# Two-layer modulated network: gated feed-forwards, windowed attention, gated recurrence

A Trainium2 kernel in raw Bass, and a series of changes to it. Each change is traced through the code, then its result is given.

The kernel runs `DEPTH` layers over 640 tokens held in `x`, each with two gated feed-forwards around a mixer of attention and a recurrent state. The sync engine streams weight strips into `w_raw`; the scalar and GpSimd engines split them into `w_hi` and `w_lo`, and the tensor engine multiplies in three passes into two PSUM pair buffers that the vector and scalar engines empty. Modulation vectors come from jobs whose weights are loaded into `ada_w` in three parts, accumulated by the vector engine into `ada_acc` and summed over partitions by the tensor engine into `m1`. The first job takes another path: matmuls straight from the three-slot `ada_w0`, which shares the memory of `ada_acc` and `ada_w`. Order between engines comes from hand-written semaphore counts, such as `ada_step` for accumulations, `ada_in` for landed parts, `strip_done` for finished strips and `x_upd` for updates of `x`.

## The inputs

The reference program's inputs, by name, type and shape:

~~~text
x_prompt: float32 [1, 128, 1024]
x_sample: float32 [1, 512, 1024]
cache_k: float32 [1, 2, 128, 8, 64]
cache_v: float32 [1, 2, 128, 8, 64]
state_C: float32 [1, 2, 2, 4, 128, 128]
state_n: float32 [1, 2, 2, 4, 128]
state_m: float32 [1, 2, 2, 4]
c: float32 [1, 1024]
c_ctx: float32 [1024]
w_ada: float32 [2, 1024, 9216]
b_ada: float32 [2, 9216]
g_norm: float32 [2, 3, 1024]
w_up1: float32 [2, 1024, 5632]
w_dn1: float32 [2, 2816, 1024]
w_in: float32 [2, 1024, 5648]
b_gates: float32 [2, 16]
g_qn: float32 [2, 64]
g_kn: float32 [2, 64]
rpb: float32 [2, 8, 15, 31]
g_hn: float32 [2, 512]
w_pa: float32 [2, 512, 1024]
w_pb: float32 [2, 512, 1024]
w_o: float32 [2, 1024, 1024]
w_up2: float32 [2, 1024, 5632]
w_dn2: float32 [2, 2816, 1024]
~~~

## The kernel

This version passes the check below. Parts that the changes do not touch are left out, as marked.

~~~python
from contextlib import ExitStack
import concourse.bass as bass
from concourse import mybir
F32 = mybir.dt.float32
F32R = mybir.dt.float32r
ACT = mybir.ActivationFunctionType
ALU = mybir.AluOpType
AX_X = mybir.AxisListType.X
P = 128
D_MODEL = 1024
KT = D_MODEL // P
DEPTH = 2
GRID_W = 64
NLAT = 512
NCTX = 128
NTOK = NLAT + NCTX
ROWS = NLAT // GRID_W
H_A, HD_A = 8, 64
H_B, HD_B = 4, 128
D_FF = 2816
N_MOD = 9
EPS = 1e-6
# ... lines 23 to 25 left out
CH = NTOK // P
LCH = NLAT // P
FF_PARTS = (8, 8, 6)
assert sum(FF_PARTS) * P == D_FF
VW = HD_B + 1
ROWP = 36
FROW = 64
QB_KEY = (0, 64, 192, 256)
QB_KIND = (0, 1, 1, 2)
WIN = 256
NUNIT = H_A * CH
C_ID, C_BO, C_ON, C_ROT, C_MASK, C_RESET = 0, 128, 256, 384, 512, 768
C_EPS = C_RESET + NTOK
C_ONE = C_EPS + 1
N_CONST = C_ONE + 1
P_GQK, P_GHN, P_BG, P_M0 = 0, 2, 6, 7
N_PAR = 8
ROW_STEPS, ROW_ABS, ROW_M = 18, 1, 8
NUM_FWD, NUM_BWD = 9, 10
NUM_STEPS = H_B * (NUM_FWD + NUM_BWD)
JOBS = N_MOD // 3
JOB_W = 3 * D_MODEL
JOB_PARTS = JOB_W // 1024
JOB_T = JOB_W // P
FFN_PAIRS = D_FF // P + 3 * KT // 2
INA_PAIRS, INB_PAIRS, OB_PAIRS, Y_PAIRS, O_PAIRS = 6, 6, 2, 2 * KT, KT // 2
MIX_PAIRS = INA_PAIRS + INB_PAIRS + OB_PAIRS + Y_PAIRS + O_PAIRS
PAIRS = 2 * FFN_PAIRS + MIX_PAIRS
SPLITS = (PAIRS + 1, PAIRS)
BUF = PAIRS // 2
X_UPD = 2 * 3 * KT + KT
X_IN = 16
H_TILES = 4 * KT
def build(nc, io):
    with ExitStack() as ctx:
        def sb(name, shape, dt=F32):
            return ctx.enter_context(nc.sbuf_tensor(name, shape, dt))
        def sem(name):
            return ctx.enter_context(nc.semaphore(name))
# ... lines 65 to 82 left out
        eps = const[:, C_EPS:C_EPS + 1]
        def area(at, *shape):
            n = 1
            for s in shape:
                n *= s
            a = pool[:, at:at + n]
            if len(shape) == 2:
                return a.rearrange("p (a b) -> p a b", b=shape[1])
            if len(shape) == 3:
                return a.rearrange("p (a b c) -> p a b c", b=shape[1], c=shape[2])
            return a
        hx, sq, rstd = area(0, 2, NTOK), area(2 * NTOK, 2, NTOK), area(4 * NTOK, NTOK)
        sg, gt, ssum = area(5 * NTOK, 2, NTOK), area(7 * NTOK, 2, NTOK), area(9 * NTOK, NTOK)
        ada_acc, ada_w = area(6400, 2, JOB_W), area(6400 + 2 * JOB_W, JOB_PARTS, 1024)
        ada_w0 = area(6400, 3, JOB_W)
        qkv = area(0, 12, NTOK)
        att = area(8 * NTOK, CH, H_A * HD_A)
        v_tok = area(7680, 8, 512)
        cache_v, cache_k = area(11776, 512), area(12288, 4, P)
        bias = area(12800, 6, 384)
        s_neg, p_att, p_t = area(15104, 2, 384), area(15872, 2, 384), area(16640, 2, 384)
        qsq, qrs = area(15104, 2, NTOK), area(16384, 1024)
        wt, st, hnum = area(5120, NTOK), area(5760, NTOK), area(6400, CH, VW)
        c_out = area(7045, 2, VW)
# ... lines 107 to 129 left out
        bank = [ctx.enter_context(nc.psum_tensor(f"pair{b}", [P, 3, 512], F32)) for b in range(2)]
        m1 = ctx.enter_context(nc.psum_tensor("m1", [P, 512], F32))
        m2 = ctx.enter_context(nc.psum_tensor("m2", [P, 512], F32))
        pa, pb = bank
        def piece1(b):
            return bank[b][:, 0:2, 0:T1]
        def piece2(b):
            return bank[b][:, 2, :].rearrange("p (a b) -> p a b", b=T2)
        def by_column(ap):
            return ap.rearrange("p (c r) -> p r c", r=ROWS)
        def by_row(ap):
            return ap.rearrange("p (r c) -> p r c", c=GRID_W)
        const_in = sem("const_in")
        par_in = sem("par_in")
        x_upd = sem("x_upd")
        landed = [sem("landed0"), sem("landed1")]
        raw_free = [sem("raw_free0"), sem("raw_free1")]
        hi_ready = [sem("hi_ready0"), sem("hi_ready1")]
        lo_ready = [sem("lo_ready0"), sem("lo_ready1")]
        strip_done = [sem("strip_done0"), sem("strip_done1")]
        taken = [sem("taken0"), sem("taken1")]
        cond_ready = sem("cond_ready")
        first_in = [sem(f"first_in{j}") for j in range(3 * JOB_PARTS)]
        ada_in = [sem(f"ada_in{j}") for j in range(JOB_PARTS)]
        first_used = sem("first_used")
        ada_step = sem("ada_step")
        acc_zeroed, ada_summed, mods = sem("acc_zeroed"), sem("ada_summed"), sem("mods")
        sq_ready, ssum_step, ms_done = sem("sq_ready"), sem("ssum_step"), sem("ms_done")
        ln_done, rstd_ready = sem("ln_done"), sem("rstd_ready")
        h_scaled, h_hi_ready, h_lo_ready = (sem(s) for s in ("h_scaled", "h_hi_ready", "h_lo_ready"))
        cache_in = sem("cache_in")
        silu_done, g_hi_ready, g_lo_ready = (sem(s) for s in ("silu_done", "g_hi_ready", "g_lo_ready"))
        gate_taken = sem("gate_taken")
        qsq_ready, qss_done, qln_done, qrs_ready, qk_normed = (sem(s) for s in ("qsq_ready", "qss_done", "qln_done", "qrs_ready", "qk_normed"))
        vt_done, vt_taken = sem("vt_done"), sem("vt_taken")
        bias_in = [sem("bias_in0"), sem("bias_in1")]
        s_done, s_taken, p_ready, pt_done, pt_taken = (sem(s) for s in ("s_done", "s_taken", "p_ready", "pt_done", "pt_taken"))
        pv_done, rinv_ready, att_ready = sem("pv_done"), sem("rinv_ready"), sem("att_ready")
        at_done, at_hi, at_lo = sem("at_done"), sem("at_hi"), sem("at_lo")
        kv_out, rope_in = sem("kv_out"), sem("rope_in")
        gq = sem("gq")
        rot_done, rope_step = sem("rot_done"), sem("rope_step")
        kt_done, kt_taken, va_done, va_taken, ones_set = (sem(s) for s in ("kt_done", "kt_taken", "va_done", "va_taken", "ones_set"))
# ... lines 173 to 184 left out
        INA = FFN_PAIRS
        INB = INA + INA_PAIRS
        OB = INB + INB_PAIRS
        YS = OB + OB_PAIRS
        OS = YS + Y_PAIRS
        F2 = OS + O_PAIRS
        def fills(l, pair):
            return l * BUF + pair // 2 + 1
        def filled(l, pair):
            return l * PAIRS + pair + 2
        def ada_steps(l, j):
            return l * (JOBS * KT) + (j + 1) * KT
        def row_of(n):
            return 32 * (n % 2) + n // 2
        def steps_before(l, n):
            return l * NUM_STEPS + (n // 2) * (NUM_FWD + NUM_BWD) + (n % 2) * NUM_FWD
        def at_views(dst, c):
            src = pa[:, c % 2, :]
            if c == LCH:
                return src.rearrange("p (f t) -> p f t", f=4), dst[:, 0:4, NLAT:NTOK]
            w = GRID_W // LCH
            return (src.rearrange("p (f c r) -> p f c r", f=4, r=ROWS),
                    dst[:, 0:4, 0:NLAT].rearrange("p f (r c) -> p f c r", r=ROWS)[:, :, c * w:(c + 1) * w, :])
        settled = sem("settled")
        def settle(eng):
            eng.sem_inc(settled, 1)
        block = ctx.enter_context(nc.Block())
        @block.sync
        def _(sp):
            for s in range(2):
                sp.sem_inc(raw_free[s], 1)
            def load(s, l, use, src):
                sp.wait_ge(raw_free[s], l * SPLITS[s] + use + 1)
                sp.dma_start(w_raw[:, s, 0:src.shape[-1]], src).then_inc(landed[s], 16)
            def stream(l, pairs, use, src):
                with sp.Fori(0, pairs) as i:
                    for s in range(2):
                        load(s, l, use[s] + i, src[l, bass.ds(i * 2 + s, 1), :, :].rearrange("a p n -> p (a n)"))
            def ada(n, at):
                for j in range(JOB_PARTS):
                    sp.wait_ge(ada_step, n * JOB_PARTS + (j + 1))
                    sp.dma_start(ada_w[:, j:j + 1, :], io["w_ada"][bass.ds(at, 1), :, j * 1024:(j + 1) * 1024]
                                 .rearrange("a p n -> p a n")).then_inc(ada_in[j], 16)
            def ffn(l, use, up, dn, dn_last, jobs):
                for f, n in enumerate(FF_PARTS):
                    first = sum(FF_PARTS[:f])
                    part, before = up[:, 2 * first:2 * (first + n)], [u + first + 4 * f for u in use]
                    if f < len(jobs):
                        with sp.Fori(0, KT) as i:
                            for s in range(2):
                                load(s, l, before[s] + i, part[l, bass.ds(i * 2 + s, 1), :, :]
                                     .rearrange("a p n -> p (a n)"))
                            ada(i + ada_steps(l, jobs[f]), i + (l * (JOBS * KT) + jobs[f] * KT))
                    else:
                        stream(l, n, before, part)
                    src = dn[:, f * KT:(f + 1) * KT] if f < 2 else dn_last
                    stream(l, KT // 2, [u + first + n + 4 * f for u in use], src)
            for k in range(KT):
                for j in range(JOB_PARTS):
                    if k >= 3:
                        sp.wait_ge(first_used, (k - 3) * JOB_PARTS + (j + 1))
                    cols = slice(j * 1024, (j + 1) * 1024)
                    sp.dma_start(ada_w0[:, k % 3, cols], io["w_ada"][(DEPTH * JOBS - 1) * KT + k, :, cols]
                                 ).then_inc(first_in[k % 3 * JOB_PARTS + j], 16)
            with sp.Fori(0, DEPTH) as l:
                ffn(l, (0, 0), io["up1"], io["dn1a"], io["dn1b"], (0, 1))
                stream(l, INA_PAIRS, (INA, INA), io["w_in"][:, 0:12])
                load(0, l, INB, io["wg"][bass.ds(l, 1)].rearrange("a p n -> p (a n)"))
                for s in range(2):
                    load(s, l, INB + 1 - s, io["w_in"][bass.ds(l, 1), 12 + s].rearrange("a p n -> p (a n)"))
                sp.wait_ge(h_lo_ready, l * H_TILES + KT + 1)
                sp.wait_ge(mods, l * (3 * JOBS) + 9)
                for h in range(H_A):
                    if h >= 2:
                        sp.wait_ge(s_taken, l * NUNIT + (h - 1) * CH)
                    sp.dma_start(bias[:, 3 * (h % 2):3 * (h % 2) + 3, :],
                                 io["bias"][bass.ds(l, 1), h].rearrange("a p k n -> p (a k) n")
# ... lines 262 to 267 left out
                with sp.Fori(0, KT) as d:
                    for s in range(2):
                        load(s, l, d * 2 + (YS + 1 - s),
                             io["w_in"][l, bass.ds(d * 2 + 28 + s, 1), :, :].rearrange("a p n -> p (a n)"))
                    for s in range(2):
                        load(s, l, d * 2 + (YS + 2 - s),
                             io["w_pab"][l, bass.ds(d * 2 + s, 1), :, :].rearrange("a p n -> p (a n)"))
                stream(l, O_PAIRS, (OS + 1, OS), io["w_o"])
                sp.wait_ge(ht_lo, (l + 1) * CH)
                settle(sp)
                ffn(l, (F2 + 1, F2), io["up2"], io["dn2a"], io["dn2b"], (2,))
            sp.wait_ge(x_upd, X_IN + DEPTH * X_UPD)
            sp.dma_start(io["y"], x[:]).then_inc(out_done, 16)
            sp.wait_ge(out_done, 16)
            sp.wait_ge(kv_out, DEPTH * 32)
            sp.wait_ge(cout_out, DEPTH * 8 * 16)
            sp.wait_ge(m_out, DEPTH * 32)
        @block.gpsimd
        def _(po):
            def split_lo(s, l, n):
                po.wait_ge(hi_ready[s], l * SPLITS[s] + n + 1)
                nc.gpsimd.tensor_tensor(w_lo[:, s, :], w_raw[:, s, :], w_hi[:, s, :].bitcast(F32),
                                        ALU.subtract).then_inc(lo_ready[s], 1)
                po.wait_ge(lo_ready[s], l * SPLITS[s] + n + 1)
                po.sem_inc(raw_free[s], 1)
            with po.Fori(0, DEPTH) as l:
                with po.Fori(0, INB) as i:
                    for s in range(2):
                        split_lo(s, l, i)
                split_lo(0, l, INB)
                po.wait_ge(qk_normed, (l + 1) * 8)
                settle(po)
                po.dma_start(io["new_k"][bass.ds(l, 1)].rearrange("a p f t -> p (a f) t"),
                             qkv[:, 4:8, NLAT:NTOK]).then_inc(kv_out, 16)
                po.wait_ge(taken[1], fills(l, INB - 1) + 1)
                settle(po)
                po.dma_start(io["new_v"][bass.ds(l, 1)].rearrange("a p f t -> p (a f) t"),
                             qkv[:, 8:12, NLAT:NTOK]).then_inc(kv_out, 16)
                for s in range(2):
                    split_lo(s, l, INB + 1 - s)
                po.wait_ge(at_done, (l + 1) * CH)
                settle(po)
                po.dma_start(pool[:, 10260:10260 + NTOK + NLAT], io["rope"]).then_inc(rope_in, 16)
                with po.Fori(1, INB_PAIRS) as i:
                    for s in range(2):
                        split_lo(s, l, i + INB + 1 - s)
                for s in range(2):
                    split_lo(s, l, OB + 1 - s)
                po.wait_ge(row_step, l * ROW_STEPS + ROW_M)
                settle(po)
                po.dma_start(io["new_m"][bass.ds(l, 1), 0].rearrange("a h o -> (a h) o"),
                             row_m[0:H_B, NTOK - 1:NTOK]).then_inc(m_out, 16)
                po.dma_start(io["new_m"][bass.ds(l, 1), 1].rearrange("a h o -> (a h) o"),
                             row_m[32:32 + H_B, NLAT:NLAT + 1]).then_inc(m_out, 16)
                for n in range(2 * H_B):
                    if n < 2:
                        po.wait_ge(cols_done, (l + 1) * 2)
                        po.wait_ge(row_step, (l + 1) * ROW_STEPS)
                    else:
                        po.wait_ge(inter_done, l * 8 + n - 1)
                    settle(po)
                    po.dma_start(c_seq[n % 2][:, 0:1, :], io["state_c"][bass.ds(l, 1), :, n, :]
                                 .rearrange("a p n -> p a n")).then_inc(c_in[n % 2], 16)
                    if n >= 1:
                        po.wait_ge(cout_ready, l * 8 + n)
                        settle(po)
                        po.dma_start(io["new_c"][bass.ds(l, 1), :, n - 1, :].rearrange("a p n -> p a n"),
                                     c_out[:, (n - 1) % 2:(n - 1) % 2 + 1, :]).then_inc(cout_out, 16)
                po.wait_ge(cout_ready, l * 8 + 8)
                settle(po)
                po.dma_start(io["new_c"][bass.ds(l, 1), :, 7, :].rearrange("a p n -> p a n"),
                             c_out[:, 1:2, :]).then_inc(cout_out, 16)
                with po.Fori(1, PAIRS - OB) as i:
                    for s in range(2):
                        split_lo(s, l, i + OB + 1 - s)
        @block.scalar
        def _(ac):
# ... lines 345 to 353 left out
            def split_hi(s, l, n):
                ac.wait_ge(strip_done[s], l * SPLITS[s] + n + 1)
                ac.wait_ge(landed[s], (l * SPLITS[s] + n) * 16 + 16)
                nc.scalar.activation(w_hi[:, s, :], w_raw[:, s, :], ACT.Copy).then_inc(hi_ready[s], 1)
            def squares(n, done, pair):
                for k in (2 * pair, 2 * pair + 1):
                    if done is not None:
                        ac.wait_ge(x_upd, done + (k + 1))
                    if k >= 3:
                        ac.wait_ge(ssum_step, n * (KT - 1) + (k - 2))
                    nc.scalar.activation(sq[:, k % 2, :] if k else ssum, x[:, k, :], ACT.Square).then_inc(sq_ready, 1)
            def norm(l, i):
                n = l * 3 + i
                ac.wait_ge(ms_done, n + 1)
                nc.scalar.activation(rstd[:, 0:T1], m1[:, 0:T1], ACT.Ln, bias=eps).then_inc(ln_done, 1)
                nc.scalar.activation(rstd[:, T1:NTOK], m2[:, 0:T2], ACT.Ln, bias=eps).then_inc(ln_done, 1)
                ac.wait_ge(ln_done, n * 2 + 2)
                nc.scalar.activation(rstd, rstd, ACT.Exp, scale=-0.5).then_inc(rstd_ready, 1)
                for k in range(KT):
                    ac.wait_ge(h_scaled, n * KT + (k + 1))
                    for g, cols in ((0, slice(0, NLAT)), (1, slice(NLAT, NTOK))):
                        ins = nc.scalar.activation(h_hi[:, k, cols], hx[:, k % 2, cols], ACT.Identity,
                                                   bias=mod[:, 3 * i * KT + k, g:g + 1])
                    ins.then_inc(h_hi_ready, 1)
            def last_pairs(l, at, n, done, next_splits=True):
                for i in range(KT // 2):
                    if i < KT // 2 - 1 or next_splits:
                        for s in range(2):
                            split_hi(s, l, at[s] + i)
                    squares(n, done, i)
            def ffn(l, base, split, j, last):
                for f, n in enumerate(FF_PARTS):
                    first = sum(FF_PARTS[:f])
                    at = base + first + 4 * f
                    with ac.Fori(0, n // 2) as q:
                        for b in range(2):
                            for s in range(2):
                                split_hi(s, l, q * 2 + (at + b + 1 + (split if s == 0 else 0)))
                            ac.wait_ge(strip_done[1], q * 2 + filled(l, at + b))
                            nc.scalar.activation(sg[:, b, 0:T1], bank[b][:, 0, 0:T1], ACT.Silu)
                            nc.scalar.activation(sg[:, b, T1:NTOK], bank[b][:, 2, 0:T2], ACT.Silu)\
                                .then_inc(silu_done, 1)
                            ac.wait_ge(taken[b], q + (fills(l, at + b) + 1))
                            nc.scalar.activation(g_hi[:, bass.ds(q * 2 + b, 1), :],
                                                 gt[:, b:b + 1, :], ACT.Copy).then_inc(g_hi_ready, 1)
                    at += n
                    if f < 2:
                        with ac.Fori(0, KT // 2) as i:
                            for s in range(2):
                                split_hi(s, l, i + (at + 1 + (split if s == 0 else 0)))
                    else:
                        last_pairs(l, (at + 1 + split, at + 1), l * 3 + 1 + 2 * j,
                                   l * X_UPD + X_IN + (2, 6)[j] * KT, not last)
            def q_rs(l, t):
                nc.scalar.activation(qrs[:, 0:NLAT], m1[:], ACT.Ln, bias=eps).then_inc(qln_done, 1)
                nc.scalar.activation(qrs[:, NLAT:NTOK], m2[:, 0:NCTX], ACT.Ln, bias=eps).then_inc(qln_done, 1)
                ac.wait_ge(qln_done, (l * 8 + t) * 2 + 2)
                nc.scalar.activation(qrs[:, 0:NTOK], qrs[:, 0:NTOK], ACT.Exp, scale=-0.5).then_inc(qrs_ready, 1)
            ac.wait_ge(x_upd, X_IN)
            for p in range(KT // 2):
                squares(0, None, p)
            with ac.Fori(0, DEPTH) as l:
                ac.wait_ge(x_upd, l * X_UPD + X_IN)
                ac.dma_start(par[:], io["par"][bass.ds(l, 1)].rearrange("a p n -> p (a n)")).then_inc(par_in, 16)
                for s in range(2):
                    split_hi(s, l, 0)
                norm(l, 0)
                ffn(l, F1, 0, 0, False)
                norm(l, 1)
                ac.wait_ge(mods, l * (3 * JOBS) + 9)
                ac.dma_start(cache_v, io["cache_v"][bass.ds(l, 1)].rearrange("a p n -> p (a n)")).then_inc(cache_in, 16)
                ac.dma_start(cache_k, io["cache_k"][bass.ds(l, 1)].rearrange("a p f n -> p (a f) n")).then_inc(cache_in, 16)
                with ac.Fori(0, INA_PAIRS) as i:
                    for s in range(2):
                        split_hi(s, l, i + (INA + 1))
                split_hi(0, l, INB + 1)
                for t in range(8):
                    n = l * 8 + t
                    ac.wait_ge(taken[(t // 2) % 2], fills(l, INA + t // 2) + 1)
                    if t >= 2:
                        ac.wait_ge(qss_done, n - 1)
                    nc.scalar.activation(qsq[:, t % 2, :], qkv[:, t, :], ACT.Square).then_inc(qsq_ready, 1)
                    if t >= 1:
                        ac.wait_ge(qss_done, n)
                        ac.wait_ge(qk_normed, n - 1) if t >= 2 else None
                        q_rs(l, t - 1)
                ac.wait_ge(qss_done, l * 8 + 8)
                ac.wait_ge(qk_normed, l * 8 + 7)
                q_rs(l, 7)
                for i in range(8):
# ... lines 444 to 528 left out
        def _(pe):
            def passes(s, k, t, out1, out2, xh, xl, begin, end, shared=False):
                w = slice(k * P, (k + 1) * P)
                for j, (a, b) in enumerate(((w_hi, xh), (w_hi, xl), (w_lo, xh))):
                    first, last = begin and j == 0, end and j == 2
                    nc.tensor.matmul(out1, a[:, s, w], b[:, t, 0:T1], start=first, stop=last)
                    mm = nc.tensor.matmul(out2, a[:, s, w], b[:, t, T1:NTOK], start=first and not (shared and s == 1),
                                          stop=last and not (shared and s == 0))
                return mm
            def strip(s, l, n, out1, out2, xh, xl, tiles):
                pe.wait_ge(lo_ready[s], l * SPLITS[s] + n + 1)
                for k, t in enumerate(tiles):
                    mm = passes(s, k, t, out1, out2, xh, xl, k == 0, k == len(tiles) - 1)
                mm.then_inc(strip_done[s], 1)
            def pair(l, at, pos, xh, xl, tiles, ready=None, extra=0, q=0, tiles1=None):
                b = at % 2
                pe.wait_ge(taken[b], q + fills(l, at))
# ... lines 546 to 553 left out
                for k in tiles:
                    pe.wait_ge(h_lo_ready, ready + (k + 1))
                    for s in range(2):
                        mm = passes(s, k, k, *out[s], xh, xl, k == 0, k == len(tiles) - 1, True)
                        if k == len(tiles) - 1:
                            mm.then_inc(strip_done[s], 1)
            def pairs(l, at, count, xh, xl, tiles, ready=None, extra=0):
                settle(pe)
                if ready is not None:
# ... lines 563 to 566 left out
                        pair(l, at + b, b, xh, xl, tiles, None, extra, q)
            def norm(l, i):
                n = l * 3 + i
                pe.wait_ge(ssum_step, n * (KT - 1) + (KT - 1))
                nc.tensor.matmul(m1[:, 0:T1], mean_ones, ssum[:, 0:T1], start=True, stop=True)
                nc.tensor.matmul(m2[:, 0:T2], mean_ones, ssum[:, T1:NTOK], start=True, stop=True).then_inc(ms_done, 1)
            def modulation(job):
                pe.wait_ge(ada_step, job * (KT * JOB_PARTS) + (KT * JOB_PARTS + JOB_PARTS))
                settle(pe)
                for t in range(JOB_T):
                    for g in range(2):
                        mm = nc.tensor.matmul(m1[:, 2 * t + g:2 * t + g + 1], ada_acc[:, g, t * P:(t + 1) * P], one,
                                              start=True, stop=True)
                mm.then_inc(ada_summed, 1)
            def ffn(l, base, extra, j, jobs):
                for f, n in enumerate(FF_PARTS):
                    at = base + sum(FF_PARTS[:f]) + 4 * f
                    pairs(l, at, n, h_hi, h_lo, range(KT), None if f else l * H_TILES + (0, 3 * KT)[j], extra)
                    pe.wait_ge(g_lo_ready, (l * 2 + j) * (D_FF // P) + sum(FF_PARTS[:f + 1]) + 2)
                    pairs(l, at + n, KT // 2, g_hi, g_lo, range(n), None, extra)
                    if f < len(jobs):
                        if f:
                            pe.wait_ge(mods, l * (3 * JOBS) + 3 * jobs[f] + 3)
                        modulation(l * JOBS + (jobs[f] + 1))
            pe.wait_ge(const_in, 48)
            pe.wait_ge(cond_ready, 1)
            for k in range(KT):
                for j in range(JOB_PARTS):
                    pe.wait_ge(first_in[k % 3 * JOB_PARTS + j], k // 3 * 16 + 16)
                    for t in range(JOB_T // JOB_PARTS):
                        at, edge = j * (JOB_T // JOB_PARTS) + t, (k, j, t)
                        mm = nc.tensor.matmul(m1[:, 2 * at:2 * at + 2], ada_w0[:, k % 3, at * P:(at + 1) * P], cond[:, k, :],
                                              start=edge == (0, 0, 0), stop=edge == (KT - 1, JOB_PARTS - 1, JOB_T // JOB_PARTS - 1))
                    mm.then_inc(first_used, 1)
            pe.sem_inc(ada_summed, 1)
            with pe.Fori(0, DEPTH) as l:
                pe.wait_ge(mods, l * (3 * JOBS) + 3)
                norm(l, 0)
                ffn(l, F1, 0, 0, (0, 1))
                pe.wait_ge(mods, l * (3 * JOBS) + 9)
                norm(l, 1)
                pairs(l, INA, INA_PAIRS, h_hi, h_lo, range(KT), l * H_TILES + KT)
                strip(0, l, INB, m1[:, 0:T1], m2[:, 0:T2], h_hi, h_lo, range(KT))
                pe.wait_ge(gate_taken, l * 2 + 2)
                for t in range(8):
                    n = l * 8 + t
                    pe.wait_ge(qsq_ready, n + 1)
                    if t >= 1:
                        pe.wait_ge(qln_done, n * 2)
                    nc.tensor.matmul(m1[:], head_ones, qsq[:, t % 2, 0:NLAT], start=True, stop=True)
                    nc.tensor.matmul(m2[:, 0:NCTX], head_ones, qsq[:, t % 2, NLAT:NTOK], start=True, stop=True)\
                        .then_inc(qss_done, 1)
                pe.wait_ge(taken[0], fills(l, INB - 2) + 1)
                pe.wait_ge(taken[1], fills(l, INB - 1) + 1)
                for i in range(8):
# ... lines 622 to 627 left out
                    mm.then_inc(vt_done, 1)
                pe.wait_ge(qk_normed, l * 8 + 8)
                pe.wait_ge(cache_in, l * 32 + 32)
                def scores(u):
                    h, qb = u // CH, u % CH
# ... lines 633 to 640 left out
                    k = cache_k[hp, h // 2, :] if qb < LCH else qkv[hp, 4 + h // 2, NLAT:NTOK]
                    nc.tensor.matmul(out[:, WIN:384], q, k, start=True, stop=True).then_inc(s_done, 1)
                def parts(u):
                    return range(3) if u % CH < LCH else range(2, 3)
# ... lines 645 to 777 left out
                    pe.wait_ge(ht_lo, l * CH + CH)
                    pair(l, YS + 1, 1, g_hi, g_lo, range(4), None, 1, d, tiles1=range(4, 8))
                pairs(l, OS, O_PAIRS, h_hi, h_lo, range(KT), l * H_TILES + 2 * KT, 1)
                norm(l, 2)
                ffn(l, F2, 1, 1, (2,))
        @block.vector
        def _(dv):
            dv.sem_inc(g_lo_ready, 2)
            dv.sem_inc(ty_step, 1)
            dv.wait_ge(const_in, 48)
            def norm(l, i):
                n, m = (l * 3 + i) * KT, l * H_TILES + (0, KT, 3 * KT)[i]
                both = ((0, slice(0, NLAT)), (1, slice(NLAT, NTOK)))
                dv.wait_ge(rstd_ready, l * 3 + i + 1)
                def low(k):
                    dv.wait_ge(h_hi_ready, m + k + 1)
                    for g, cols in both:
                        ins = nc.vector.scalar_tensor_tensor(h_lo[:, k, cols], hx[:, k % 2, cols],
                                                             mod[:, 3 * i * KT + k, g:g + 1],
                                                             h_hi[:, k, cols].bitcast(F32), ALU.add, ALU.subtract)
                    ins.then_inc(h_lo_ready, 1)
                for k in range(KT):
                    if k >= 2:
                        dv.wait_ge(h_lo_ready, m + k - 1)
                    for g, cols in both:
                        ins = nc.vector.scalar_tensor_tensor(hx[:, k % 2, cols], x[:, k, cols], mod_a[:, i, k, g:g + 1],
                                                             rstd[:, cols], ALU.mult, ALU.mult)
                    ins.then_inc(h_scaled, 1)
                    if k >= 1:
                        low(k - 1)
                low(KT - 1)
            def sum_squares(n, pair):
                for k in (2 * pair, 2 * pair + 1):
                    if k == 0:
                        continue
                    dv.wait_ge(sq_ready, n * KT + (k + 1))
                    if k >= 2:
                        dv.wait_ge(ssum_step, n * (KT - 1) + (k - 1))
                    nc.vector.tensor_tensor(ssum, ssum, sq[:, k % 2, :], ALU.add).then_inc(ssum_step, 1)
            def zero_acc(job):
                nc.vector.memset(ada_acc, 0.0).then_inc(acc_zeroed, 1)
                dv.wait_ge(acc_zeroed, job)
            def ada(n, k):
                for j in range(JOB_PARTS):
                    dv.wait_ge(ada_in[j], n * 16 + (16 - 16 * KT))
                    dv.wait_ge(ada_step, n * JOB_PARTS + (j + 1))
                    for g in range(2):
                        cols = slice(j * 1024, (j + 1) * 1024)
                        ins = nc.vector.scalar_tensor_tensor(ada_acc[:, g:g + 1, cols], ada_w[:, j:j + 1, :],
                                                             cond[:, bass.ds(k, 1), g:g + 1].rearrange("p a b -> p (a b)"),
                                                             ada_acc[:, g:g + 1, cols], ALU.mult, ALU.add)
                    ins.then_inc(ada_step, 1)
            def modulation(job, i, at):
                dv.wait_ge(ada_summed, job + 1)
                nc.vector.tensor_tensor(mod[:, i * JOB_T:(i + 1) * JOB_T, :],
                                        m1[:, 0:2 * JOB_T].rearrange("p (j g) -> p j g", g=2),
                                        job_par[:, bass.ds(at, JOB_T), None].broadcast_to([P, JOB_T, 2]),
                                        ALU.add).then_inc(mods, 1)
                dv.wait_ge(mods, job * 3 + 1)
                nc.vector.scalar_tensor_tensor(
                    mod_a[:, i], mod[:, (3 * i + 1) * KT:(3 * i + 2) * KT, :], 1.0,
                    job_par[:, bass.ds(at + JOB_T, KT), None].broadcast_to([P, KT, 2]), ALU.add, ALU.mult).then_inc(mods, 1)
                nc.vector.tensor_scalar(gate[:, i], mod[:, (3 * i + 2) * KT:(3 * i + 3) * KT, :],
                                        1.0 if i == 1 else 0.5, None, ALU.mult).then_inc(mods, 1)
                dv.wait_ge(mods, job * 3 + 3)
            def add_to_x(l, at, done, which, q=0):
                b = at % 2
                dv.wait_ge(strip_done[1], q * 2 + filled(l, at))
                dv.wait_ge(x_upd, done)
                for s in range(2):
                    t = done_tile(q, b, s)
                    end = s * T2 + NLAT - T1
                    for g, cols, ps in ((0, slice(0, T1), bank[b][:, s:s + 1, 0:T1]),
                                        (0, slice(T1, NLAT), bank[b][:, 2:3, s * T2:end]),
                                        (1, slice(NLAT, NTOK), bank[b][:, 2:3, end:(s + 1) * T2])):
                        ins = nc.vector.scalar_tensor_tensor(x[:, t, cols], ps, gate_at(which, t, g), x[:, t, cols],
                                                             ALU.mult, ALU.add)
                    ins.then_inc(x_upd, 1)
                dv.wait_ge(x_upd, done + 2)
                dv.sem_inc(taken[b], 1)
            def done_tile(q, b, s):
                return bass.ds(q * 4 + (2 * b + s), 1)
            def gate_at(which, t, g):
                return gate[:, which, t, g]
            def add_pairs(l, at, done, which, n=None):
                if n is not None:
                    for p in range(KT // 2):
                        if p >= 1:
                            sum_squares(n, p - 1)
                        add_to_x(l, at + p % 2, done + 2 * p, which, p // 2)
                    sum_squares(n, KT // 2 - 1)
                    return
                settle(dv)
                with dv.Fori(0, KT // 4) as q:
                    for b in range(2):
                        add_to_x(l, at + b, q * 4 + (done + 2 * b), which, q)
            def ffn(l, base, j, jobs):
                step = JOB_T + KT
                for f, n in enumerate(FF_PARTS):
                    first = sum(FF_PARTS[:f])
                    at = base + first + 4 * f
                    if f < len(jobs):
                        zero_acc(l * JOBS + (jobs[f] + 1))
                    settle(dv)
                    with dv.Fori(0, n // 2) as q:
                        for b in range(2):
                            if f < len(jobs):
                                ada(q * 2 + (b + ada_steps(l, jobs[f])), q * 2 + b)
                            done = q * 2 + (l * 2 + j) * (D_FF // P) + (first + b)
                            dv.wait_ge(silu_done, done + 1)
                            dv.wait_ge(g_lo_ready, done + 1)
                            nc.vector.tensor_tensor(gt[:, b, 0:T1], sg[:, b, 0:T1], bank[b][:, 1, 0:T1], ALU.mult)
                            nc.vector.tensor_tensor(gt[:, b, T1:NTOK], sg[:, b, T1:NTOK], bank[b][:, 2, T2:2 * T2],
                                                    ALU.mult).then_inc(taken[b], 1)
                            dv.wait_ge(g_hi_ready, done + 1)
                            nc.vector.tensor_tensor(g_lo[:, bass.ds(q * 2 + b, 1), :], gt[:, b:b + 1, :],
                                                    g_hi[:, bass.ds(q * 2 + b, 1), :].bitcast(F32), ALU.subtract)\
                                .then_inc(g_lo_ready, 1)
                    add_pairs(l, at + n, l * X_UPD + (X_IN + (0, 4 * KT)[j] + f * KT), 2 * j,
                              l * 3 + 1 + 2 * j if f == 2 else None)
                    if f < len(jobs):
                        job = jobs[f]
                        modulation(l * JOBS + (job + 1), (job + 1) % JOBS, l * (JOBS * step) + job * step)
            dv.wait_ge(cond_ready, 1)
            dv.wait_ge(first_used, JOB_PARTS * KT)
            dv.sem_inc(ada_step, JOB_PARTS * (KT + 1))
            modulation(0, 0, (DEPTH * JOBS - 1) * (JOB_T + KT))
            for p in range(KT // 2):
                sum_squares(0, p)
            with dv.Fori(0, DEPTH) as l:
                norm(l, 0)
                ffn(l, F1, 0, (0, 1))
                norm(l, 1)
                dv.wait_ge(par_in, l * 16 + 16)
                settle(dv)
                with dv.Fori(0, INA_PAIRS // 2) as q:
                    for b in range(2):
                        dv.wait_ge(strip_done[1], q * 2 + filled(l, INA + b))
                        for s in range(2):
                            dst = by_column(qkv[:, bass.ds(q * 4 + (2 * b + s), 1), 0:NLAT].rearrange("p a n -> p (a n)"))
                            end = s * T2 + NLAT - T1
                            nc.vector.tensor_copy(dst[:, 0:R1, :], by_row(bank[b][:, s, 0:T1]))
                            nc.vector.tensor_copy(dst[:, R1:ROWS, :], by_row(bank[b][:, 2, s * T2:end]))
                        nc.vector.tensor_copy(qkv[:, bass.ds(q * 4 + 2 * b, 2), NLAT:NTOK],
# ... lines 922 to 928 left out
                nc.vector.tensor_scalar(small[:, 73:74], par[:, P_GQK:P_GQK + 1], HD_A ** -0.5, None, ALU.mult)\
                    .then_inc(gq, 1)
                dv.wait_ge(gq, l + 1)
                for t in range(8):
                    dv.wait_ge(qrs_ready, l * 8 + t + 1)
                    g = small[:, 73:74] if t < 4 else par[:, P_GQK + 1:P_GQK + 2]
                    nc.vector.scalar_tensor_tensor(qkv[:, t, :], qkv[:, t, :], g, qrs[:, 0:NTOK], ALU.mult, ALU.mult)\
                        .then_inc(qk_normed, 1)
                for u in range(NUNIT + 2):
                    n = l * NUNIT + u
                    if u < NUNIT:
# ... lines 940 to 947 left out
                        nc.vector.tensor_tensor_reduce(s_neg[:, u % 2, lo:384], pa[:, u % 2, lo:384],
                                                       bias[:, 3 * (h % 2) + kind, lo:384], -1.0, 3.0e38,
                                                       ALU.add, ALU.min, stat[:, 0, u:u + 1]).then_inc(s_taken, 1)
                    if 1 <= u <= NUNIT:
                        dv.wait_ge(p_ready, n)
                        nc.vector.reciprocal(stat[:, 2, u - 1:u], stat[:, 1, u - 1:u]).then_inc(rinv_ready, 1)
                    if u >= 2:
                        v = u - 2
# ... lines 956 to 989 left out
                def step(ins):
                    ins.then_inc(row_step, 1)
                    at[0] = at[0] + 1
                    dv.wait_ge(row_step, at[0])
# ... lines 994 to 1020 left out
                def chunks(ap):
                    return ap.rearrange("p (c t) -> p c t", t=P)
# ... lines 1023 to 1104 left out
                def h_low(c):
                    dv.wait_ge(ht_hi, l * CH + c + 1)
                    v.tensor_tensor(g_lo[:, 4:8, c * P:(c + 1) * P], hbt[:, c % 2, :].rearrange("p (f t) -> p f t", f=4),
                                    g_hi[:, 4:8, c * P:(c + 1) * P].bitcast(F32), ALU.subtract).then_inc(ht_lo, 1)
# ... lines 1109 to 1135 left out
def kernel(x_prompt, x_sample, cache_k, cache_v, state_C, state_n, state_m, c, c_ctx,
# ... lines 1137 to 1141 left out
    A = np.asarray
    f32 = np.float32
    def strips(w):
        w = A(w)
        l, k, n = w.shape
        return w.reshape(l, k // P, P, n // P, P).transpose(0, 3, 2, 1, 4).reshape(l, n // P, P, k)
    def columns(v, tiles):
        v = A(v)
        return v.reshape(v.shape[0], -1, tiles, P).transpose(0, 3, 1, 2).reshape(v.shape[0], P, -1)
    def interleave(a, b):
        return np.stack([a, b], axis=2).reshape(a.shape[0], -1, *a.shape[2:])
    def up(w):
        s = strips(w)
        return interleave(s[:, :D_FF // P], s[:, D_FF // P:])
    def down(w):
        w, out, r = A(w), [], 0
        for n in FF_PARTS:
            out.append(strips(w[:, r:r + n * P]))
            r += n * P
        return np.concatenate(out[:2], axis=1), out[2]
# ... lines 1162 to 1170 left out
    par[:, :, P_GQK] = np.tile(A(g_qn), (1, 2))
    par[:, :, P_GQK + 1] = np.tile(A(g_kn), (1, 2))
# ... lines 1173 to 1203 left out
    rope[:, :NLAT] = np.tile(np.cos(ang).T, (2, 1))
    rope[:, NLAT:NTOK] = 1.0
    rope[:, NTOK:] = np.tile(np.sin(ang).T, (2, 1))
# ... lines 1207 to 1236 left out
    for name, a in arrays.items():
        a = np.ascontiguousarray(a)
        feed[f"in_{name}"] = a
        io[name] = nc.dram_tensor(f"in_{name}", a.shape, F32, kind="ExternalInput").ap()
    for name, shape in outs.items():
        io[name] = nc.dram_tensor(f"out_{name}", shape, F32, kind="ExternalOutput").ap()
# ... lines 1243 to 1245 left out
    def cache(a):
        return a.transpose(0, 3, 2, 1).reshape(1, DEPTH, NCTX, H_A, HD_A)
# ... lines 1248 to 1253 left out
~~~

## The check

Each version is built for the chip and then run in the instruction-level simulator with its race detector on. The run must end, and the outputs must be finite and agree with the reference within bounds. A version can fail by a data race (a PSUM bank conflict among them), a semaphore race, a deadlock, NaN or inf, wrong values, a read of memory that it has not written, or a refusal by the build. The simulator fills memory that was never written with NaN and refuses most reads of bytes that still belong to an earlier tile.

## Change 1, to the kernel above

~~~diff
--- before.py
+++ after.py
@@ -94,7 +94,7 @@
         hx, sq, rstd = area(0, 2, NTOK), area(2 * NTOK, 2, NTOK), area(4 * NTOK, NTOK)
         sg, gt, ssum = area(5 * NTOK, 2, NTOK), area(7 * NTOK, 2, NTOK), area(9 * NTOK, NTOK)
         ada_acc, ada_w = area(6400, 2, JOB_W), area(6400 + 2 * JOB_W, JOB_PARTS, 1024)
-        ada_w0 = area(6400, 3, JOB_W)
+        ada_w0 = area(6400 + 2 * JOB_W, 2, JOB_W)
         qkv = area(0, 12, NTOK)
         att = area(8 * NTOK, CH, H_A * HD_A)
         v_tok = area(7680, 8, 512)
@@ -149,9 +149,9 @@
         strip_done = [sem("strip_done0"), sem("strip_done1")]
         taken = [sem("taken0"), sem("taken1")]
         cond_ready = sem("cond_ready")
-        first_in = [sem(f"first_in{j}") for j in range(3 * JOB_PARTS)]
+        first_in = [sem(f"first_in{j}") for j in range(2 * JOB_PARTS)]
         ada_in = [sem(f"ada_in{j}") for j in range(JOB_PARTS)]
-        first_used = sem("first_used")
+        first_dv, first_pe = sem("first_dv"), sem("first_pe")
         ada_step = sem("ada_step")
         acc_zeroed, ada_summed, mods = sem("acc_zeroed"), sem("ada_summed"), sem("mods")
         sq_ready, ssum_step, ms_done = sem("sq_ready"), sem("ssum_step"), sem("ms_done")
@@ -241,11 +241,14 @@
                     stream(l, KT // 2, [u + first + n + 4 * f for u in use], src)
             for k in range(KT):
                 for j in range(JOB_PARTS):
-                    if k >= 3:
-                        sp.wait_ge(first_used, (k - 3) * JOB_PARTS + (j + 1))
+                    if k >= 2:
+                        if j < JOB_PARTS - 1:
+                            sp.wait_ge(first_dv, (k - 2) * (JOB_PARTS - 1) + (j + 1))
+                        else:
+                            sp.wait_ge(first_pe, k - 1)
                     cols = slice(j * 1024, (j + 1) * 1024)
-                    sp.dma_start(ada_w0[:, k % 3, cols], io["w_ada"][(DEPTH * JOBS - 1) * KT + k, :, cols]
-                                 ).then_inc(first_in[k % 3 * JOB_PARTS + j], 16)
+                    sp.dma_start(ada_w0[:, k % 2, cols], io["w_ada"][(DEPTH * JOBS - 1) * KT + k, :, cols]
+                                 ).then_inc(first_in[k % 2 * JOB_PARTS + j], 16)
             with sp.Fori(0, DEPTH) as l:
                 ffn(l, (0, 0), io["up1"], io["dn1a"], io["dn1b"], (0, 1))
                 stream(l, INA_PAIRS, (INA, INA), io["w_in"][:, 0:12])
@@ -573,7 +576,9 @@
             def modulation(job):
                 pe.wait_ge(ada_step, job * (KT * JOB_PARTS) + (KT * JOB_PARTS + JOB_PARTS))
                 settle(pe)
-                for t in range(JOB_T):
+                sum_partitions(JOB_T)
+            def sum_partitions(tiles):
+                for t in range(tiles):
                     for g in range(2):
                         mm = nc.tensor.matmul(m1[:, 2 * t + g:2 * t + g + 1], ada_acc[:, g, t * P:(t + 1) * P], one,
                                               start=True, stop=True)
@@ -590,15 +595,17 @@
                         modulation(l * JOBS + (jobs[f] + 1))
             pe.wait_ge(const_in, 48)
             pe.wait_ge(cond_ready, 1)
+            j, tiles = JOB_PARTS - 1, JOB_T // JOB_PARTS
             for k in range(KT):
-                for j in range(JOB_PARTS):
-                    pe.wait_ge(first_in[k % 3 * JOB_PARTS + j], k // 3 * 16 + 16)
-                    for t in range(JOB_T // JOB_PARTS):
-                        at, edge = j * (JOB_T // JOB_PARTS) + t, (k, j, t)
-                        mm = nc.tensor.matmul(m1[:, 2 * at:2 * at + 2], ada_w0[:, k % 3, at * P:(at + 1) * P], cond[:, k, :],
-                                              start=edge == (0, 0, 0), stop=edge == (KT - 1, JOB_PARTS - 1, JOB_T // JOB_PARTS - 1))
-                    mm.then_inc(first_used, 1)
-            pe.sem_inc(ada_summed, 1)
+                pe.wait_ge(first_in[k % 2 * JOB_PARTS + j], k // 2 * 16 + 16)
+                for t in range(tiles):
+                    at = j * tiles + t
+                    mm = nc.tensor.matmul(m1[:, 2 * at:2 * at + 2], ada_w0[:, k % 2, at * P:(at + 1) * P], cond[:, k, :],
+                                          start=k == 0 and t == 0, stop=k == KT - 1 and t == tiles - 1)
+                mm.then_inc(first_pe, 1)
+            pe.wait_ge(first_dv, KT * (JOB_PARTS - 1))
+            pe.wait_ge(first_pe, KT)
+            sum_partitions(j * tiles)
             with pe.Fori(0, DEPTH) as l:
                 pe.wait_ge(mods, l * (3 * JOBS) + 3)
                 norm(l, 0)
@@ -816,7 +823,7 @@
                     nc.vector.tensor_tensor(ssum, ssum, sq[:, k % 2, :], ALU.add).then_inc(ssum_step, 1)
             def zero_acc(job):
                 nc.vector.memset(ada_acc, 0.0).then_inc(acc_zeroed, 1)
-                dv.wait_ge(acc_zeroed, job)
+                dv.wait_ge(acc_zeroed, job + 1)
             def ada(n, k):
                 for j in range(JOB_PARTS):
                     dv.wait_ge(ada_in[j], n * 16 + (16 - 16 * KT))
@@ -898,10 +905,20 @@
                     if f < len(jobs):
                         job = jobs[f]
                         modulation(l * JOBS + (job + 1), (job + 1) % JOBS, l * (JOBS * step) + job * step)
+            zero_acc(0)
             dv.wait_ge(cond_ready, 1)
-            dv.wait_ge(first_used, JOB_PARTS * KT)
+            for k in range(KT):
+                for j in range(JOB_PARTS - 1):
+                    dv.wait_ge(first_in[k % 2 * JOB_PARTS + j], k // 2 * 16 + 16)
+                    if k >= 1:
+                        dv.wait_ge(first_dv, (k - 1) * (JOB_PARTS - 1) + (j + 1))
+                    cols = slice(j * 1024, (j + 1) * 1024)
+                    for g in range(2):
+                        ins = nc.vector.scalar_tensor_tensor(ada_acc[:, g, cols], ada_w0[:, k % 2, cols], cond[:, k, g:g + 1],
+                                                             ada_acc[:, g, cols], ALU.mult, ALU.add)
+                    ins.then_inc(first_dv, 1)
+            modulation(0, 0, (DEPTH * JOBS - 1) * (JOB_T + KT))
             dv.sem_inc(ada_step, JOB_PARTS * (KT + 1))
-            modulation(0, 0, (DEPTH * JOBS - 1) * (JOB_T + KT))
             for p in range(KT // 2):
                 sum_squares(0, p)
             with dv.Fori(0, DEPTH) as l:
@@ -909,6 +926,9 @@
                 ffn(l, F1, 0, (0, 1))
                 norm(l, 1)
                 dv.wait_ge(par_in, l * 16 + 16)
+                settle(dv)
+                nc.vector.tensor_scalar(small[:, 73:74], par[:, P_GQK:P_GQK + 1], HD_A ** -0.5, None, ALU.mult)\
+                    .then_inc(gq, 1)
                 settle(dv)
                 with dv.Fori(0, INA_PAIRS // 2) as q:
                     for b in range(2):
~~~

The change splits the first modulation job between vector and tensor engines over a two-slot `ada_w0`, and adds a second write of `small[:, 73:74]` that increments `gq`. Two things are to be checked: whether all reads of `ada_w0` finish before `ada_step` lets loads into `ada_w` start, and whether `dv.wait_ge(gq, l + 1)` covers the last write of `small[:, 73:74]` before it is read.

`ada_w` starts at 6400 + 2 * `JOB_W`, where slot 0 of the new `ada_w0` also starts. The vector engine reads parts 0 and 1 over `KT` rows, 16 increments of `first_dv`; the tensor engine reads part 2, 8 increments of `first_pe`. `sum_partitions(j * tiles)` runs after waits for 16 and 8, and its last matmul raises `ada_summed`. The vector engine's `modulation` waits for that before `dv.sem_inc(ada_step, JOB_PARTS * (KT + 1))`, and the first load into `ada_w` needs 25. The first place holds.

`gq` now rises twice a layer. In layer 0 the write ahead of the `INA_PAIRS` loop makes it 1 and the write after the loop makes it 2. `dv.wait_ge(gq, l + 1)` asks for 1, which the first write already gave. The multiply for `t` = 0 then reads `small[:, 73:74]` as `g`; its other wait, `qrs_ready`, comes from `q_rs`, which does not wait on `gq`.

The Trainium skill's VectorE page states that program order does not make a read after a write on that engine safe without a semaphore, so the second write is unordered against that read. Both writes store the same product of the same `par` column, so a chip would read an equal number, but the order is missing.

Verdict: it fails with a data race.

Result: the version failed with a data race.

~~~text
RaceCondition: Single-core race (core 0)
READ(small) without proper synchronization with prior op WRITE(small) which is DVE instruction #390, but this READ is only synchronized with DVE instructions through #389.
Prior Instruction I-10896 : DVE TensorScalarPtr out=[dt.float32@small_set+73:[[80, 128], [1, 1]]] in=[dt.float32@par_set:[[8, 128], [1, 1]], 0.125] op0=AluOpType.mult reverse0=False op1=AluOpType.bypass reverse1=False apply_transpose=False is_tensor_scalar_addr=False is_scalar_tensor_tensor=False is_tensor_tensor_scan=False negate_second_output=False  update:S[gq]++1
[cut]
~~~

## Change 2, to the kernel above

~~~diff
--- before.py
+++ after.py
@@ -151,7 +151,6 @@
         cond_ready = sem("cond_ready")
         first_in = [sem(f"first_in{j}") for j in range(3 * JOB_PARTS)]
         ada_in = [sem(f"ada_in{j}") for j in range(JOB_PARTS)]
-        first_used = sem("first_used")
         ada_step = sem("ada_step")
         acc_zeroed, ada_summed, mods = sem("acc_zeroed"), sem("ada_summed"), sem("mods")
         sq_ready, ssum_step, ms_done = sem("sq_ready"), sem("ssum_step"), sem("ms_done")
@@ -242,7 +241,7 @@
             for k in range(KT):
                 for j in range(JOB_PARTS):
                     if k >= 3:
-                        sp.wait_ge(first_used, (k - 3) * JOB_PARTS + (j + 1))
+                        sp.wait_ge(ada_step, (k - 2) * JOB_PARTS + (j + 1))
                     cols = slice(j * 1024, (j + 1) * 1024)
                     sp.dma_start(ada_w0[:, k % 3, cols], io["w_ada"][(DEPTH * JOBS - 1) * KT + k, :, cols]
                                  ).then_inc(first_in[k % 3 * JOB_PARTS + j], 16)
@@ -597,7 +596,7 @@
                         at, edge = j * (JOB_T // JOB_PARTS) + t, (k, j, t)
                         mm = nc.tensor.matmul(m1[:, 2 * at:2 * at + 2], ada_w0[:, k % 3, at * P:(at + 1) * P], cond[:, k, :],
                                               start=edge == (0, 0, 0), stop=edge == (KT - 1, JOB_PARTS - 1, JOB_T // JOB_PARTS - 1))
-                    mm.then_inc(first_used, 1)
+                    mm.then_inc(ada_step, 1)
             pe.sem_inc(ada_summed, 1)
             with pe.Fori(0, DEPTH) as l:
                 pe.wait_ge(mods, l * (3 * JOBS) + 3)
@@ -784,6 +783,7 @@
         def _(dv):
             dv.sem_inc(g_lo_ready, 2)
             dv.sem_inc(ty_step, 1)
+            dv.sem_inc(ada_step, JOB_PARTS)
             dv.wait_ge(const_in, 48)
             def norm(l, i):
                 n, m = (l * 3 + i) * KT, l * H_TILES + (0, KT, 3 * KT)[i]
@@ -899,8 +899,7 @@
                         job = jobs[f]
                         modulation(l * JOBS + (job + 1), (job + 1) % JOBS, l * (JOBS * step) + job * step)
             dv.wait_ge(cond_ready, 1)
-            dv.wait_ge(first_used, JOB_PARTS * KT)
-            dv.sem_inc(ada_step, JOB_PARTS * (KT + 1))
+            dv.wait_ge(ada_step, JOB_PARTS * (KT + 1))
             modulation(0, 0, (DEPTH * JOBS - 1) * (JOB_T + KT))
             for p in range(KT // 2):
                 sum_squares(0, p)
~~~

The change drops `first_used` and counts the first job's matmuls on `ada_step`, which the vector engine now starts at `JOB_PARTS`. Two things are to be checked: whether the wait for `(k - 2) * JOB_PARTS + (j + 1)` proves that the `ada_w0` part being overwritten has been read, and whether the first `ada` loads into `ada_w` touch no `ada_w0` slot the tensor engine still reads.

`ada_step` now collects 3 from the vector stream and 24 from the tensor engine, one per group of matmuls. Those matmuls wait on `const_in`, `cond_ready` and `first_in`, none of which the vector stream raises, so its 3 is not ordered before them. The loads for `k` = 0 to 2 have no `ada_step` wait, so up to nine groups can finish before the sync engine passes its first one, at `k` = 3, `j` = 0, for 4.

That 4 can be made of the 3 and the first group, or of four groups, the last being `k` = 1, `j` = 0, before the 3 arrives. Two unordered engines can each complete the wait, which is a semaphore race. A chip would not be harmed: either sum contains the first group, and matmuls complete in program order, so part 0 of slot 0 has been read.

`ada_w` coincides with slot 2 of `ada_w0`, last read at `k` = 5, the 18th group. The first `ada` loads need 25 to 27, hence at least 22 groups, so the second place holds. The ambiguous wait remains.

Verdict: it fails with a semaphore race.

Result: the version failed with a semaphore race.

~~~text
SemaphoreRace: PE (I-3461) increments semaphore 128:ada_step from 6 to 7 and is not ordered after SP (I-64)'s wait for it >= 4, which can be met by DVE (I-9816) (incremented it to 3) and also by this update: on hardware the wait may pass after either.
~~~

## Change 3, to the kernel above

~~~diff
--- before.py
+++ after.py
@@ -94,7 +94,6 @@
         hx, sq, rstd = area(0, 2, NTOK), area(2 * NTOK, 2, NTOK), area(4 * NTOK, NTOK)
         sg, gt, ssum = area(5 * NTOK, 2, NTOK), area(7 * NTOK, 2, NTOK), area(9 * NTOK, NTOK)
         ada_acc, ada_w = area(6400, 2, JOB_W), area(6400 + 2 * JOB_W, JOB_PARTS, 1024)
-        ada_w0 = area(6400, 3, JOB_W)
         qkv = area(0, 12, NTOK)
         att = area(8 * NTOK, CH, H_A * HD_A)
         v_tok = area(7680, 8, 512)
@@ -149,9 +148,7 @@
         strip_done = [sem("strip_done0"), sem("strip_done1")]
         taken = [sem("taken0"), sem("taken1")]
         cond_ready = sem("cond_ready")
-        first_in = [sem(f"first_in{j}") for j in range(3 * JOB_PARTS)]
         ada_in = [sem(f"ada_in{j}") for j in range(JOB_PARTS)]
-        first_used = sem("first_used")
         ada_step = sem("ada_step")
         acc_zeroed, ada_summed, mods = sem("acc_zeroed"), sem("ada_summed"), sem("mods")
         sq_ready, ssum_step, ms_done = sem("sq_ready"), sem("ssum_step"), sem("ms_done")
@@ -239,13 +236,8 @@
                         stream(l, n, before, part)
                     src = dn[:, f * KT:(f + 1) * KT] if f < 2 else dn_last
                     stream(l, KT // 2, [u + first + n + 4 * f for u in use], src)
-            for k in range(KT):
-                for j in range(JOB_PARTS):
-                    if k >= 3:
-                        sp.wait_ge(first_used, (k - 3) * JOB_PARTS + (j + 1))
-                    cols = slice(j * 1024, (j + 1) * 1024)
-                    sp.dma_start(ada_w0[:, k % 3, cols], io["w_ada"][(DEPTH * JOBS - 1) * KT + k, :, cols]
-                                 ).then_inc(first_in[k % 3 * JOB_PARTS + j], 16)
+            with sp.Fori(0, KT) as i:
+                ada(i, i + (DEPTH * JOBS - 1) * KT)
             with sp.Fori(0, DEPTH) as l:
                 ffn(l, (0, 0), io["up1"], io["dn1a"], io["dn1b"], (0, 1))
                 stream(l, INA_PAIRS, (INA, INA), io["w_in"][:, 0:12])
@@ -274,7 +266,6 @@
                              io["w_pab"][l, bass.ds(d * 2 + s, 1), :, :].rearrange("a p n -> p (a n)"))
                 stream(l, O_PAIRS, (OS + 1, OS), io["w_o"])
                 sp.wait_ge(ht_lo, (l + 1) * CH)
-                settle(sp)
                 ffn(l, (F2 + 1, F2), io["up2"], io["dn2a"], io["dn2b"], (2,))
             sp.wait_ge(x_upd, X_IN + DEPTH * X_UPD)
             sp.dma_start(io["y"], x[:]).then_inc(out_done, 16)
@@ -590,15 +581,7 @@
                         modulation(l * JOBS + (jobs[f] + 1))
             pe.wait_ge(const_in, 48)
             pe.wait_ge(cond_ready, 1)
-            for k in range(KT):
-                for j in range(JOB_PARTS):
-                    pe.wait_ge(first_in[k % 3 * JOB_PARTS + j], k // 3 * 16 + 16)
-                    for t in range(JOB_T // JOB_PARTS):
-                        at, edge = j * (JOB_T // JOB_PARTS) + t, (k, j, t)
-                        mm = nc.tensor.matmul(m1[:, 2 * at:2 * at + 2], ada_w0[:, k % 3, at * P:(at + 1) * P], cond[:, k, :],
-                                              start=edge == (0, 0, 0), stop=edge == (KT - 1, JOB_PARTS - 1, JOB_T // JOB_PARTS - 1))
-                    mm.then_inc(first_used, 1)
-            pe.sem_inc(ada_summed, 1)
+            modulation(0)
             with pe.Fori(0, DEPTH) as l:
                 pe.wait_ge(mods, l * (3 * JOBS) + 3)
                 norm(l, 0)
@@ -784,6 +767,7 @@
         def _(dv):
             dv.sem_inc(g_lo_ready, 2)
             dv.sem_inc(ty_step, 1)
+            dv.sem_inc(ada_step, JOB_PARTS)
             dv.wait_ge(const_in, 48)
             def norm(l, i):
                 n, m = (l * 3 + i) * KT, l * H_TILES + (0, KT, 3 * KT)[i]
@@ -816,10 +800,10 @@
                     nc.vector.tensor_tensor(ssum, ssum, sq[:, k % 2, :], ALU.add).then_inc(ssum_step, 1)
             def zero_acc(job):
                 nc.vector.memset(ada_acc, 0.0).then_inc(acc_zeroed, 1)
-                dv.wait_ge(acc_zeroed, job)
+                dv.wait_ge(acc_zeroed, job + 1)
             def ada(n, k):
                 for j in range(JOB_PARTS):
-                    dv.wait_ge(ada_in[j], n * 16 + (16 - 16 * KT))
+                    dv.wait_ge(ada_in[j], n * 16 + 16)
                     dv.wait_ge(ada_step, n * JOB_PARTS + (j + 1))
                     for g in range(2):
                         cols = slice(j * 1024, (j + 1) * 1024)
@@ -867,7 +851,6 @@
                         add_to_x(l, at + p % 2, done + 2 * p, which, p // 2)
                     sum_squares(n, KT // 2 - 1)
                     return
-                settle(dv)
                 with dv.Fori(0, KT // 4) as q:
                     for b in range(2):
                         add_to_x(l, at + b, q * 4 + (done + 2 * b), which, q)
@@ -878,7 +861,6 @@
                     at = base + first + 4 * f
                     if f < len(jobs):
                         zero_acc(l * JOBS + (jobs[f] + 1))
-                    settle(dv)
                     with dv.Fori(0, n // 2) as q:
                         for b in range(2):
                             if f < len(jobs):
@@ -898,9 +880,10 @@
                     if f < len(jobs):
                         job = jobs[f]
                         modulation(l * JOBS + (job + 1), (job + 1) % JOBS, l * (JOBS * step) + job * step)
+            zero_acc(0)
             dv.wait_ge(cond_ready, 1)
-            dv.wait_ge(first_used, JOB_PARTS * KT)
-            dv.sem_inc(ada_step, JOB_PARTS * (KT + 1))
+            with dv.Fori(0, KT) as i:
+                ada(i, i)
             modulation(0, 0, (DEPTH * JOBS - 1) * (JOB_T + KT))
             for p in range(KT // 2):
                 sum_squares(0, p)
@@ -909,7 +892,6 @@
                 ffn(l, F1, 0, (0, 1))
                 norm(l, 1)
                 dv.wait_ge(par_in, l * 16 + 16)
-                settle(dv)
                 with dv.Fori(0, INA_PAIRS // 2) as q:
                     for b in range(2):
                         dv.wait_ge(strip_done[1], q * 2 + filled(l, INA + b))
~~~

The change runs the first modulation job through the common `ada` path in place of `ada_w0` and its matmuls, and removes four `settle` calls. Two things are to be checked: whether the counts of `ada_step`, `ada_in` and `acc_zeroed` match their waits from job 0 onward, and whether the waits ahead of the affected loops and loads still order them without `settle`.

The vector stream starts `ada_step` at 3. The sync engine's load for trip `n` waits for `n * JOB_PARTS + (j + 1)`: 1 to 3 for trip 0, and 4 for part 0 of trip 1, which only the accumulation of part 0 of trip 0 supplies, itself behind `ada_in[0]` at 16. The same threshold puts each accumulation into `ada_acc` after the previous one of its part. Eight trips end at 27, the value `modulation(0)` awaits. Job 1 begins at `n` = 8 with `ada_in[j]` at 128, so `n * 16 + 16` = 144 is the ninth load. `zero_acc(0)` makes `acc_zeroed` 1 and `zero_acc(1)` makes it 2, as `job + 1` asks.

`settle` executes `eng.sem_inc(settled, 1)`, and an increment holds nothing back. `sp.wait_ge(ht_lo, (l + 1) * CH)` still precedes the second `ffn`, the `acc_zeroed` wait precedes the loops with a job, and `dv.wait_ge(par_in, l * 16 + 16)` precedes the `INA_PAIRS` loop. Inside the loops `add_to_x` waits on `strip_done[1]` and `x_upd`, and the gating waits on `silu_done` and `g_lo_ready`. Each access keeps the wait that orders it.

Verdict: it passes the check.

Result: the version passed the check.

## Change 4, on top of change 3

~~~diff
--- before.py
+++ after.py
@@ -148,16 +148,19 @@
         strip_done = [sem("strip_done0"), sem("strip_done1")]
         taken = [sem("taken0"), sem("taken1")]
         cond_ready = sem("cond_ready")
+        first_in = [sem(f"first_in{j}") for j in range(2 * JOB_PARTS)]
         ada_in = [sem(f"ada_in{j}") for j in range(JOB_PARTS)]
+        first_dv, first_pe = sem("first_dv"), sem("first_pe")
         ada_step = sem("ada_step")
         acc_zeroed, ada_summed, mods = sem("acc_zeroed"), sem("ada_summed"), sem("mods")
         sq_ready, ssum_step, ms_done = sem("sq_ready"), sem("ssum_step"), sem("ms_done")
         ln_done, rstd_ready = sem("ln_done"), sem("rstd_ready")
         h_scaled, h_hi_ready, h_lo_ready = (sem(s) for s in ("h_scaled", "h_hi_ready", "h_lo_ready"))
-        cache_in = sem("cache_in")
+        cache_in, pick_in = sem("cache_in"), sem("pick_in")
         silu_done, g_hi_ready, g_lo_ready = (sem(s) for s in ("silu_done", "g_hi_ready", "g_lo_ready"))
         gate_taken = sem("gate_taken")
-        qsq_ready, qss_done, qln_done, qrs_ready, qk_normed = (sem(s) for s in ("qsq_ready", "qss_done", "qln_done", "qrs_ready", "qk_normed"))
+        qsq_ready, qss_done, qln_done, qrs_ready = (sem(s) for s in ("qsq_ready", "qss_done", "qln_done", "qrs_ready"))
+        q_rms_done, qk_normed = sem("q_rms_done"), sem("qk_normed")
         vt_done, vt_taken = sem("vt_done"), sem("vt_taken")
         bias_in = [sem("bias_in0"), sem("bias_in1")]
         s_done, s_taken, p_ready, pt_done, pt_taken = (sem(s) for s in ("s_done", "s_taken", "p_ready", "pt_done", "pt_taken"))
@@ -266,6 +269,7 @@
                              io["w_pab"][l, bass.ds(d * 2 + s, 1), :, :].rearrange("a p n -> p (a n)"))
                 stream(l, O_PAIRS, (OS + 1, OS), io["w_o"])
                 sp.wait_ge(ht_lo, (l + 1) * CH)
+                settle(sp)
                 ffn(l, (F2 + 1, F2), io["up2"], io["dn2a"], io["dn2b"], (2,))
             sp.wait_ge(x_upd, X_IN + DEPTH * X_UPD)
             sp.dma_start(io["y"], x[:]).then_inc(out_done, 16)
@@ -581,7 +585,15 @@
                         modulation(l * JOBS + (jobs[f] + 1))
             pe.wait_ge(const_in, 48)
             pe.wait_ge(cond_ready, 1)
-            modulation(0)
+            for k in range(KT):
+                for j in range(JOB_PARTS):
+                    pe.wait_ge(ada_in[j], k * 16 + 16)
+                    for t in range(JOB_T // JOB_PARTS):
+                        at, edge = j * (JOB_T // JOB_PARTS) + t, (k, j, t)
+                        mm = nc.tensor.matmul(m1[:, 2 * at:2 * at + 2], ada_w[:, j, t * P:(t + 1) * P], cond[:, k, :],
+                                              start=edge == (0, 0, 0), stop=edge == (KT - 1, JOB_PARTS - 1, JOB_T // JOB_PARTS - 1))
+                    mm.then_inc(ada_step, 1)
+            pe.sem_inc(ada_summed, 1)
             with pe.Fori(0, DEPTH) as l:
                 pe.wait_ge(mods, l * (3 * JOBS) + 3)
                 norm(l, 0)
@@ -800,7 +812,7 @@
                     nc.vector.tensor_tensor(ssum, ssum, sq[:, k % 2, :], ALU.add).then_inc(ssum_step, 1)
             def zero_acc(job):
                 nc.vector.memset(ada_acc, 0.0).then_inc(acc_zeroed, 1)
-                dv.wait_ge(acc_zeroed, job + 1)
+                dv.wait_ge(acc_zeroed, job)
             def ada(n, k):
                 for j in range(JOB_PARTS):
                     dv.wait_ge(ada_in[j], n * 16 + 16)
@@ -851,6 +863,7 @@
                         add_to_x(l, at + p % 2, done + 2 * p, which, p // 2)
                     sum_squares(n, KT // 2 - 1)
                     return
+                settle(dv)
                 with dv.Fori(0, KT // 4) as q:
                     for b in range(2):
                         add_to_x(l, at + b, q * 4 + (done + 2 * b), which, q)
@@ -861,6 +874,7 @@
                     at = base + first + 4 * f
                     if f < len(jobs):
                         zero_acc(l * JOBS + (jobs[f] + 1))
+                    settle(dv)
                     with dv.Fori(0, n // 2) as q:
                         for b in range(2):
                             if f < len(jobs):
@@ -880,10 +894,8 @@
                     if f < len(jobs):
                         job = jobs[f]
                         modulation(l * JOBS + (job + 1), (job + 1) % JOBS, l * (JOBS * step) + job * step)
-            zero_acc(0)
             dv.wait_ge(cond_ready, 1)
-            with dv.Fori(0, KT) as i:
-                ada(i, i)
+            dv.wait_ge(ada_step, JOB_PARTS * (KT + 1))
             modulation(0, 0, (DEPTH * JOBS - 1) * (JOB_T + KT))
             for p in range(KT // 2):
                 sum_squares(0, p)
~~~

The change computes the first modulation job with tensor-engine matmuls reading `ada_w` directly, counts them on `ada_step`, restores three of the four `settle` calls and declares several semaphores. Two things are to be checked: whether the `ada_step` count that admits each load into `ada_w` proves the matmuls reading that part have finished, and whether `m1` holds the complete sums when the vector engine's `modulation` reads it.

The vector stream adds 3 to `ada_step`, and the load for trip `i`, part `j` waits for `i * JOB_PARTS + (j + 1)`. The tensor engine's first group needs `ada_in[0]` at 16, whose load needed 1, so the 3 precedes every matmul increment. Group (`k`, `j`) brings the count to 3 + 3 * `k` + `j` + 1, exactly the threshold for loading part `j` of trip `k + 1`. The increment sits on the group's eighth matmul, and matmuls complete in program order, so that part of `ada_w` has been read. Job 1 at `n` = 8 waits for 25 to 27, the groups of `k` = 7, and its `ada_in[j]` target of 144 is the ninth load.

`start` is set only at (0, 0, 0). It clears the written-bits of the single bank of `m1`; each of the 48 columns is overwritten at `k` = 0 and then accumulated over the other `KT - 1` trips. `pe.sem_inc(ada_summed, 1)` does not prove all the matmuls complete, but `dv.wait_ge(ada_step, JOB_PARTS * (KT + 1))` asks for 27 = 3 + 24, all groups. The tensor engine's `norm(l, 0)` overwrites `m1` only after `mods` reaches 3, so the sums are complete and intact when read.

Verdict: it passes the check.

Result: the version passed the check.
